# A change to a kernel

A Trainium2 kernel in Tile. Each change is traced through the code before it is run; then its result is given, and at the end why.

## The inputs

From the reference program:

~~~python
D_MODEL = 1024
BATCH = 1
SEQ = 256
DEPTH = 1
GRID_W = 64
CTX_LEN = 256
ATT_HEADS = 8
ATT_KV_HEADS = 2
ATT_GROUP = ATT_HEADS // ATT_KV_HEADS
ATT_HEAD_DIM = 64
ATT_WIDTH = ATT_HEADS * ATT_HEAD_DIM
ATT_KV_WIDTH = ATT_KV_HEADS * ATT_HEAD_DIM
WINDOW = 128
BLOCK = 128
ROPE_BASE = 10000.0
HG_WIDTH = D_MODEL // 2
HG_EXPAND = 128
HG_HEADS = HG_WIDTH // HG_EXPAND
CHUNK = 64
D_FF = 2816
N_MOD = 9
IN_WIDTH = ATT_WIDTH + 2 * ATT_KV_WIDTH + 5 * HG_WIDTH + 2 * D_MODEL
EPS = 1e-6
NEG_INF = -1e30
DEPTH_2 = 2
N_AB_LAYERS = (DEPTH_2 + 1) // 2
N_C_LAYERS = DEPTH_2 // 2
RW_HEADS = 8
RW_HEAD_DIM = 64
RW_DIM = RW_HEADS * RW_HEAD_DIM
DECAY_LORA = 64
ICLR_LORA = 64
GATE_LORA = 128
RW_COLS = 3 * RW_DIM + 2 * DECAY_LORA + 2 * ICLR_LORA + GATE_LORA
RW_SPLITS = (RW_DIM, 2 * RW_DIM, 3 * RW_DIM, 3 * RW_DIM + DECAY_LORA, 3 * RW_DIM + 2 * DECAY_LORA,
             3 * RW_DIM + 2 * DECAY_LORA + ICLR_LORA, 3 * RW_DIM + 2 * DECAY_LORA + 2 * ICLR_LORA)
def setup_inputs(seed=0):
    out = dict(first_inputs(seed))
    for name, value in second_inputs(seed + 1).items():
        if name != "x":
            out[name + "_2"] = value
    return out
def setup_inputs(seed=0):
    import zlib
    import numpy as np
    out = dict(_drawn_inputs(seed))
    spreads = {}
    factors = {'norm_pre': 3.459,
     'norm_post': 3.553,
     'attn_sink': 8.0,
     'hgrn_lb_bwd': 2.862,
     'hgrn_norm': 7.136,
     'norm1_g_2': 2.855,
     'rw_w2_2': 3.354,
     'rw_ln_w_2': 3.634,
     'rw_ln_b_2': 3.663,
     'mla_g_qa_2': 6.811,
     'mla_g_kva_2': 3.649,
     'mla_g_q_2': 8.0,
     'mla_g_k_2': 8.0,
     'gqa_g_q_2': 6.496,
     'gqa_g_k_2': 8.0}
    for name, (base, spread) in spreads.items():
        noise = np.random.default_rng([zlib.crc32(name.encode()), seed]).standard_normal(out[name].shape)
        drawn = base * np.exp(spread * noise) if base else spread * noise
        out[name] = jnp.asarray(drawn.astype(out[name].dtype))
    for name, factor in factors.items():
        out[name] = (out[name] * factor).astype(out[name].dtype)
    return out
~~~

## The kernel

This version passes the check below. Parts that the changes do not touch are left out, as marked.

~~~python
import contextlib
import itertools
import math
import numpy as np
import concourse.bass as bass
import concourse.tile as tile
from concourse import mybir
F32 = mybir.dt.float32
BF16 = mybir.dt.bfloat16
F32R = mybir.dt.float32r
I32 = mybir.dt.int32
U32 = mybir.dt.uint32
AF = mybir.ActivationFunctionType
OP = mybir.AluOpType
AX = mybir.AxisListType
PSUM = bass.MemoryType.PSUM
D = 1024
T = 256
FF = 2816
EPS = 1e-6
RW = 1920
NE = 16
LDEC = -math.exp(-0.5)
WBUFS = {"raw": 4, "hi": 2}
_MIX = ("ui", "li", "ls", "win0", "win1")
def _consts():
    i = np.arange(128)
    s, t = i[:, None], i[None, :]
    same = (s // 64) == (t // 64)
# ... lines 30 to 78 left out
    small = np.concatenate([16.0 - e, np.tile([4.0, 3.0, 2.0, 1.0], 1), np.zeros(12)]).astype(np.float32)
    small = np.broadcast_to(small, (128, 32)).copy()
    return names, {"k_tri": tri, "k_mix": mix, "k_lv": np.ascontiguousarray(lv, np.float32),
                   "k_hl": np.ascontiguousarray(hl, np.float32), "k_cs": cs, "k_small": small}
def _rep(ap, n, offset, cols):
    return bass.AP(tensor=ap.tensor, offset=ap.offset + offset, ap=[[0, n], [1, cols]])
class _HT:
    def __init__(self, net, nk, ntok, name, t=None):
        self.per = 1024 // ntok
        self.tiles = [[(t or net.t)(min(self.per, nk - k), ntok, dt=F32R, name=f"{name}_{z}") for k in range(0, nk, self.per)]
                      for z in "hl"]
    def part(self, z, k, c0, n):
        return self.tiles[z][k // self.per][:, k % self.per, c0:c0 + n]
    def pair(self, k, c0, n):
        return self.part(0, k, c0, n), self.part(1, k, c0, n)
    def both(self, k, nk, c0, n):
        a = k % self.per
        return [self.tiles[z][k // self.per][:, a:a + nk, c0:c0 + n] for z in (0, 1)]
class _Net:
    def __init__(self, tc, io, dbg=None):
        self.tc, self.nc, self.io, self.dbg = tc, tc.nc, io, dbg or {}
        self.slots = None
        self.fill = self.wx = None
        self.wn = {"raw": 0, "hi": 0}
    def pool(self, name, bufs=1, **kw):
        return self.tc.tile_pool(name=name, bufs=bufs, **kw)
    @contextlib.contextmanager
    def phase(self, name, **counts):
        with self.pool(name, reuse_waits="tile") as p:
            own = {k: (p, n) for k, n in dict(dict(q=4, b=8, f=8), **counts).items()}
            before, self.slots = self.slots, dict(dict(s=(self.small, 32), h=(self.small, 6)), **own)
            yield self.slots
            self.slots = before
    def within(self, slots, steps):
        while True:
            before, self.slots = self.slots, slots
            done = next(steps, self) is self
            self.slots = before
            if done:
                return
            yield
    def t(self, *shape, dt=F32, name="t"):
        n = int(np.prod(shape))
        for size, key in ((32, "s"), (128, "h"), (256, "q"), (520, "b"), (1024, "f")):
            if n <= size:
                p, bufs = self.slots[key]
                return p.tile([128, *shape], dt, name=name, tag="sl_" + key, bufs=bufs)
        raise ValueError(shape)
    def ht(self, nk, ntok, name, t=None):
        return _HT(self, nk, ntok, name, t)
    def rows(self, name):
        return [self.t(1024, name=f"{name}{i}") for i in range(2)]
    def acc(self, name="acc"):
        return self.ps.tile([128, 512], F32, name=name, tag="acc", bufs=4)
    def sm(self, name="sm"):
        return self.ps.tile([128, 512], F32, name=name, tag="sm", bufs=4)
    def dram(self, shape, dt, name):
        return self.tc.dram_tile(shape, dt, name=name)
    def dma(self, out, in_):
        return self.nc.sync.dma_start(out=out, in_=in_)
    def mm(self, out, lhsT, rhs, start=True, stop=True):
        self.nc.tensor.matmul(out, lhsT=lhsT, rhs=rhs, start=start, stop=stop)
    def mm3(self, out, l, r, start, stop):
        mm = self.nc.tensor.matmul
        mm(out, lhsT=l[0], rhs=r[0], start=start, stop=False)
        mm(out, lhsT=l[0], rhs=r[1], start=False, stop=False)
        mm(out, lhsT=l[1], rhs=r[0], start=False, stop=stop)
    def tr(self, out, in_):
        self.nc.tensor.transpose(out, in_, self.ident[:in_.shape[0], :in_.shape[0]])
    def act(self, out, in_, f=AF.Copy, **kw):
        self.nc.scalar.activation(out, in_, f, **kw)
    def cp(self, out, in_):
        self.nc.vector.tensor_copy(out=out, in_=in_)
    def tt(self, out, a, b, op, e=None):
        (e or self.nc.vector).tensor_tensor(out=out, in0=a, in1=b, op=op)
    def ts(self, out, a, s1, s2, op0, op1=None, e=None):
        kw = dict(op1=op1) if op1 is not None else {}
        (e or self.nc.vector).tensor_scalar(out=out, in0=a, scalar1=s1, scalar2=s2, op0=op0, **kw)
    def stt(self, out, a, s, b, op0, op1, **kw):
        self.nc.vector.scalar_tensor_tensor(out=out, in0=a, scalar=s, in1=b, op0=op0, op1=op1, **kw)
    def red(self, out, in_, op=OP.add):
        self.nc.vector.tensor_reduce(out=out, in_=in_, axis=AX.X, op=op)
    def split(self, parts, src, e=None):
        self.act(parts[0], src)
        self.tt(parts[1], src, parts[0], OP.subtract, e)
    def rsqrt(self, ss, n, eps):
        m = ss.shape[1]
        t, r = self.t(m, name="rs_t"), self.t(m, name="rs_r")
        self.ts(t, ss, 1.0 / n, eps, OP.mult, OP.add)
        self.tt(r, t, self.mhalf[:, :m], OP.pow, e=self.nc.gpsimd)
        return r
    def row_rms(self, x, n, eps=EPS):
        ss = self.t(1, name="rms_ss")
        self.act(self.junk[:, :n], x, AF.Square, accum_out=ss)
        return self.rsqrt(ss, n, eps)
    def diag(self, r):
        dg = self.t(128, name="diag")
        self.ts(dg, self.ident, r, None, OP.mult)
        return dg
    def w_pool(self, n, extra):
        self.wn[n] += 1
        base = WBUFS[n]
        if self.wx is None or self.wn[n] % (base + extra) < base:
            return self.wp, base
        return self.wx, extra
    def w_raw(self, a, b):
        p, n = self.w_pool("raw", 5)
        return p.tile([128, a, b], F32, name="w_raw", tag="w_raw", bufs=n)
    def w_split(self, raw, e=None):
        p, n = self.w_pool("hi", 1)
        parts = [p.tile([128, *raw.shape[1:]], F32R, name=f"w_{z}", tag=f"w_{z}", bufs=n) for z in ("hi", "lo")]
        self.split(parts, raw, e)
        return parts
    def w(self, ap, a, b, e=None):
        raw = self.w_raw(a, b)
        self.dma(raw, ap.rearrange("(k p) f -> p k f", p=128))
        return self.w_split(raw, e)
    def w_by(self, w, e):
        return lambda k0, kn, c0, n: self.w(w[k0 * 128:(k0 + kn) * 128, c0:c0 + n], kn, n, e)
    def w_cat(self, wg, wu):
        def load(k0, kn, c0, n):
            raw = self.w_raw(kn, 512)
            for i, w in enumerate((wg, wu)):
                self.dma(raw[:, :, i * 256:(i + 1) * 256], w[k0 * 128:(k0 + kn) * 128, :].rearrange("(k p) f -> p k f", p=128))
            return self.w_split(raw)
        return load
    def dump(self, name, ap):
        if name in self.dbg:
            self.dma(self.dbg[name], ap)
    def setup(self, es):
        nc, io = self.nc, self.io
        c = self.cpool = es.enter_context(self.pool("cpool"))
        self.ps = es.enter_context(self.pool("ps", space=PSUM))
        self.wp = es.enter_context(self.pool("wp"))
        self.small = es.enter_context(self.pool("small", reuse_waits="tile"))
        names, _ = _consts()
        tri = c.tile([128, len(names), 128], F32, name="tri")
# ... lines 216 to 218 left out
        self.ident_r = c.tile([128, 128], F32R, name="ident_r")
        self.cp(self.ident_r, self.ident)
        self.ksm = c.tile([128, 32], F32, name="ksm")
        self.dma(self.ksm, io["k_small"])
        self.mhalf = c.tile([128, 16], F32, name="mhalf")
        nc.gpsimd.memset(self.mhalf, -0.5)
        self.id64 = c.tile([128, 64], F32, name="id64")
        self.cp(self.id64[0:64], self.ident[0:64, 0:64])
        self.cp(self.id64[64:128], self.ident[64:128, 64:128])
        self.junk = c.tile([128, 1024], BF16, name="junk")
        self.rw = [c.tile([128, 8, 16], F32R, name=f"rw{z}") for z in "hl"]
        self.us_b, self.ones_b = [c.tile([128, 128], BF16, name=f"{n}_b") for n in ("us", "ones")]
        self.cp(self.us_b, self.k["us"])
        self.cp(self.ones_b, self.k["ones"])
        self.tokr = c.tile([128, 4, 2], BF16, name="tokr")
        self.vT = c.tile([128, 128], F32, name="vT")
# ... lines 235 to 259 left out
    def modulating(self):
        with self.pool("adp", side="right") as self.adp:
            self.biasr = self.adp.tile([128, 512], F32, name="biasr")
            self.nc.gpsimd.memset(self.biasr, 0.0)
            self.aT = [self.adp.tile([128, 8, 32], F32, name=f"aT{i}") for i in range(2)]
            for i, a in enumerate(self.aT):
                self.nc.vector.memset(a, 0.0)
                self.cp(a[:, :, 0:2], self.vT[:, i * 16:i * 16 + 16].rearrange("p (v k) -> p k v", v=2))
            yield
    def ada(self, pool, which, w, bias, boff, ncols, tag, groups):
        rows = self.dram([2, ncols], F32, f"ada_{tag}")
        for g in range((ncols + 2047) // 2048):
# ... lines 272 to 286 left out
            m = self.adp.tile([128, 512], F32, name="ada_m", bufs=1)
# ... lines 288 to 293 left out
            t = pool.tile([128, 4, 4, 2], F32, name=f"mt_{tag}{g}")
# ... lines 295 to 300 left out
    def tick(self, n=1):
        for _ in range(n):
            if self.fill is not None and next(self.fill, self) is self:
                self.fill = None
    def drain(self):
        while self.fill is not None:
            self.tick()
    def pre(self, groups, jshift, jscale, v, gcol):
        def mod_T(j):
            g, s = divmod(2 * j, 4)
            return groups[g][1][:, :, s:s + 2, v].rearrange("p b c -> p c b")
        gs, sh = self.t(8, name="pre_gs"), self.t(8, name="pre_sh")
        self.cp(sh.rearrange("p (c b) -> p c b", c=2), mod_T(jshift))
        self.stt(gs.rearrange("p (c b) -> p c b", c=2), mod_T(jscale), 1.0,
                 self.vT[:, gcol:gcol + 8].rearrange("p (c b) -> p c b", c=2), OP.add, OP.mult)
        return gs, sh
    def gate(self, groups, j, v, post=None, scale=1.0):
        out = self.t(1024, name="gate")
        rows = groups[0][0]
        self.dma(out, _rep(rows, 128, v * rows.shape[1] + j * 1024, 1024))
        if post is not None:
            gp = self.t(1024, name="gate_post")
            self.dma(gp, _rep(post[0], 128, post[1], 1024))
            self.stt(out, out, scale, gp, OP.mult, OP.mult)
        return out
    def norm_T(self, groups, name="h"):
        tiles, cols = [], []
        for xs, gs, sh in groups:
            c0 = len(tiles) * 128
            for x in xs:
                tiles.append((x, self.diag(self.row_rms(x, D))))
            cols.append((c0, len(tiles) * 128, gs, sh))
        n = len(tiles) * 128
        ht = self.ht(8, n, name)
        for kk in range(8):
            ps = self.sm()
            for i, (x, dg) in enumerate(tiles):
                self.mm(ps[:, i * 128:(i + 1) * 128], x[:, kk * 128:(kk + 1) * 128], dg)
            h = self.t(n, name="nt_h")
            hi, lo = ht.pair(kk, 0, n)
            for c0, c1, gs, sh in cols:
                if kk % 2:
                    self.act(h[:, c0:c1], ps[:, c0:c1], AF.Identity, scale=gs[:, kk:kk + 1], bias=sh[:, kk:kk + 1])
                else:
                    self.ts(h[:, c0:c1], ps[:, c0:c1], gs[:, kk:kk + 1], sh[:, kk:kk + 1], OP.mult, OP.add)
            if kk % 2:
                self.cp(hi, h)
                self.tt(lo, h, hi, OP.subtract)
            else:
                self.act(hi, h)
                self.tt(lo, h, hi, OP.subtract, self.nc.gpsimd)
        return ht
    def post(self, x, y, G):
        self.stt(y, y, self.row_rms(y, D), G, OP.mult, OP.mult)
        self.tt(x, x, y, OP.add)
    def gated_to(self, x, G):
        def use(i, c, n, ps):
            t = self.t(512, name="gt_t")
            self.tt(t[:, :n], ps[:, :n], G[:, c:c + n], OP.mult)
            self.tt(x[i][:, c:c + n], x[i][:, c:c + n], t[:, :n], OP.add, self.nc.gpsimd if i % 2 else None)
        return use
    def transpose_split(self, rows, nk, name):
        ht = self.ht(nk, 256, name)
        for k2 in range(0, nk, 2):
            ps = self.sm()
            for a in range(2):
                for i in range(2):
                    self.tr(ps[:, (a * 2 + i) * 128:(a * 2 + i + 1) * 128], rows(i, k2 + a))
            self.split(ht.both(k2, 2, 0, 256), ps.rearrange("p (a t) -> p a t", a=2))
        return ht
    def proj(self, ht, toks, w, K, chunks, use, kofs=0):
        kt = K // 128
        toks = [t if isinstance(t, tuple) else (ht, t) for t in toks]
        for grp in chunks:
            ps = {}
            step = max(1, min(kt, 1024 // max(n for _, n in grp)))
            for k0 in range(0, kt, step):
                kn = min(step, kt - k0)
                for c0, n in grp:
                    wt = w(k0, kn, c0, n) if callable(w) else self.w(w[k0 * 128:(k0 + kn) * 128, c0:c0 + n], kn, n)
                    for i, (src, tcol) in enumerate(toks):
                        if k0 == 0:
                            ps[i, c0] = self.acc()
                        for k in range(kn):
                            kk = k0 + k
                            self.mm3(ps[i, c0][:, :n], src.pair(kofs + kk, tcol, 128),
                                     (wt[0][:, k, :], wt[1][:, k, :]), kk == 0, kk == kt - 1)
            for c0, n in grp:
                for i in range(len(toks)):
                    use(i, c0, n, ps[i, c0])
    def to_rows(self, y):
        def use(i, c, n, ps):
            self.cp(y[i][:, c:c + n], ps[:, :n])
        return use
    def ffn512(self, ht, w_in, w_out, y):
        gsz = 4
        for g0 in range(0, 22, gsz):
# ... lines 398 to 419 left out
            for dh in range(2):
# ... lines 421 to 428 left out
                for t in range(4):
# ... lines 430 to 432 left out
                    else:
                        self.tt(d, d, po[t], OP.add)
    def ffn256(self, ht, w_in, w_out, y):
        for g0 in range(0, 22, 4):
            fs = range(g0, min(22, g0 + 4), 2)
# ... lines 438 to 454 left out
            for dh in range(2):
# ... lines 456 to 463 left out
                for t in range(2):
# ... lines 465 to 467 left out
                    else:
                        self.tt(d, d, po[t], OP.add)
    def attend(self, npair, q_of, k_of, v_of, nk, scale, o_t, ok, sink=None, mask=None):
        nkt = nk // 128
        for pr in range(npair):
# ... lines 473 to 506 left out
    def rope(self, out, x, cs, nh, hd, view=None):
        q = hd // 4
        a, b = self.t(nh, hd, name="ro_a"), self.t(nh, hd, name="ro_b")
        self.tt(a, x, cs[:, None, 0:hd].to_broadcast([128, nh, hd]), OP.mult)
        xv = x.rearrange("p h (g s q) -> p h g s q", g=2, s=2)
        bv = b.rearrange("p h (g s q) -> p h g s q", g=2, s=2)
        sv = cs[:, None, hd:2 * hd].rearrange("p o (g s q) -> p o g s q", g=2, s=2)
        for s in range(2):
            self.tt(bv[:, :, :, s, :], xv[:, :, :, 1 - s, :], sv[:, :, :, s, :].to_broadcast([128, nh, 2, q]), OP.mult)
        view = view or (lambda z: z)
        self.tt(out, view(a), view(b), OP.add)
    def head_norm(self, x, nh, hd, gain):
        t = self.t(nh, hd, name="hn_t")
        self.act(t, x, AF.Square)
        ss = self.t(nh, name="hn_ss")
        self.red(ss, t)
        r = self.rsqrt(ss, hd, EPS)
        self.tt(x, x, r[:, :, None].to_broadcast([128, nh, hd]), OP.mult)
        self.tt(x, x, gain[:, None, :].to_broadcast([128, nh, hd]), OP.mult)
# ... lines 526 to 544 left out
        lb, om = self.t(1024, name="lb"), self.t(1024, name="lb1")
# ... lines 546 to 548 left out
    def mixer1(self, ht):
# ... lines 550 to 554 left out
        lb, om = self.lower_bounds()
# ... lines 556 to 558 left out
        sq, hg, q, gs = [], [], [], []
        def use(i, c, n, ps):
            if c == 512:
                self.cp(kv[i], ps[:, :256])
            elif c in (1280, 1792):
                self.act(fz[i][:, c - 1280:c - 768], ps, AF.Sigmoid)
            elif c == 2304:
                self.cp(v[i], ps)
            elif c == 768:
                sq.append(self.t(512, name="sq"))
                self.act(sq[i], ps, AF.Silu)
            elif c == 0:
                q.append(self.t(512, name="aq"))
                self.cp(q[i], ps)
            elif c == 2816:
                hg.append(self.t(512, name="hgate"))
                self.act(hg[i], ps, AF.Silu)
            else:
                gs.append(self.t(512, name="gsig"))
                self.act(gs[-1], ps, AF.Sigmoid)
        self.proj(ht, (0, 128, 256, 384), w_in, D, [[(1280, 512)], [(1792, 512)], [(2304, 512)], [(512, 256)]], use)
        self.proj(ht, (0, 128), w_in, D, [[(768, 512), (2816, 512)], [(0, 512)], [(3328, 512), (3840, 512)], [(4352, 512), (4864, 512)]], use)
        def gsig(i, c):
            return gs[(c // 512) * 2 + i]
# ... lines 583 to 590 left out
        S = self.t(8, 128, name="hS")
# ... lines 592 to 611 left out
        def to_T(dst, rows, c0):
            for h2 in range(2):
                ps = self.sm()
                for h in range(2):
                    for i in range(2):
                        c = c0 + (2 * h2 + h) * 128
                        self.tr(ps[:, (h * 2 + i) * 128:(h * 2 + i + 1) * 128], rows[i][:, c:c + 128])
                self.act(dst[:, 2 * h2:2 * h2 + 2, :], ps.rearrange("p (h t) -> p h t", h=2))
# ... lines 620 to 648 left out
                    def half(z, u):
                        return z.rearrange("p h (n g) -> p (h n) g", g=2 * h)[:, :, u * h:(u + 1) * h]
# ... lines 651 to 704 left out
        ps = self.sm()
# ... lines 706 to 709 left out
        def mask(qt):
            return (128, self.k["win0"]) if qt == 0 else (0, self.k["win1"])
# ... lines 712 to 717 left out
        def use_a(i, c, n, ps):
            self.tt(mrg[i][:, c:c + n], ps[:, :n], gsig(i, c), OP.mult)
        def use_r(i, c, n, ps):
            t = self.t(512, name="mg_t")
            self.tt(t, ps[:, :n], gsig(i, 1024 + c), OP.mult)
            self.tt(mrg[i][:, c:c + n], mrg[i][:, c:c + n], t, OP.add)
# ... lines 724 to 731 left out
    def row(self, name, off, n):
        t = self.t(n, name="row")
        self.dma(t, _rep(self.io[name], 128, off, n))
        return t
    def ab_params(self, pool):
# ... lines 737 to 747 left out
        ps = self.sm()
        self.tr(ps[:, :128], vr)
        self.lv = pool.tile([128, 24, 64], BF16, name="lv")
        self.nc.gpsimd.dma_start(out=self.lv, in_=self.io["k_lv"])
        self.pc = pool.tile([128, 96], F32, name="pc")
# ... lines 753 to 761 left out
        self.rkb = pool.tile([128, 4, 128], F32, name="rkb")
        for c in range(4):
            self.ts(self.rkb[:, c, :], self.k["bo"], self.col("rw_r_k_2", c), None, OP.mult)
    def col(self, n, j):
        c = self.pcn[n] + j
        return self.pc[:, c:c + 1]
    def proj_T(self, ht, w, kt, blocks, use):
        for j in range(0, len(blocks), 2):
            pair = blocks[j:j + 2]
            ps = self.acc()
            for a, (c0, n) in enumerate(pair):
                wt = self.w(w[:, c0:c0 + n], kt, n, self.nc.gpsimd if a else None)
                for k in range(kt):
                    self.mm3(ps[:n, a * 256:(a + 1) * 256], (wt[0][:, k, :], wt[1][:, k, :]), ht.pair(k, 0, 256), k == 0, k == kt - 1)
            use(pair, ps.rearrange("p (a t) -> p a t", a=2))
    def head_sums(self, x):
        ps = self.sm()
        for i in range(2):
            for c in range(2):
                o = i * 4 + 2 * c
                self.mm(ps[:, o:o + 2], x[:, c, i * 128:(i + 1) * 128], self.k["bo"][:, 0:128:64])
        return ps[:, :8]
    def head_spread(self, r):
        rb = self.t(8, 64, name="hs_r")
        self.cp(rb, r[:, :, None].to_broadcast([128, 8, 64]))
        ps = self.sm()
        for c in range(2):
            for i in range(2):
                h = i * 4 + 2 * c
                o = c * 256 + i * 128
                self.mm(ps[:, o:o + 128], rb[:, h:h + 2, :].rearrange("p h d -> p (h d)"), self.ident)
        return ps.rearrange("p (a t) -> p a t", a=2)
    def mixer_ab(self, ht, keep, is_x, result):
# ... lines 795 to 798 left out
        def mixed(blocks, dst):
            def use(pair, ps):
                n = len(pair)
                pp, s = self.t(2, 258, name="ab_pp"), self.t(2, 256, name="ab_s")
                pool.memset(pp[:, :, 0:258:257], 0.0)
                self.act(pp[:, :n, 1:257], ps[:, :n, :])
                self.tt(s[:, :n], pp[:, :n, 0:256], pp[:, :n, 2:258], OP.add, e=pool)
                for a, (c0, _) in enumerate(pair):
                    b = c0 // 128
                    o = dst(b)
                    self.act(o, ps[:, a, :], scale=col(("rw_mu_2", -1.0), b))
                    self.stt(o, s[:, a], col(("rw_mu_2", 0.5), b), o, OP.mult, OP.add)
            self.proj_T(ht, w_in, 8, [(128 * b, 128) for b in blocks], use)
        LO = [self.t(256, name="ab_lo") for _ in range(3)]
# ... lines 813 to 820 left out
        for d in range(2):
            r = slice(64 * d, 64 * d + 64)
            b0 = self.row("rw_w0_2", d * 512, 512)
            for i in range(2):
# ... lines 825 to 828 left out
                self.act(sg[d, i], sg[d, i], AF.Sigmoid)
        om = self.ht(4, 256, "ab_om")
        orw = [self.ht(2, 256, "ab_orw") for _ in range(2)]
        r0, r1 = [self.rwkv(hf, mixed, LO, sg, a2, g2, keep, is_x, orw[hf]) for hf in range(2)]
        la = self.mla(ht, keep, is_x, om)
        for g in (r0, la, r1, r0):
            next(g)
        for n, r in ((5, r0), (9, r1)):
            for j, _ in enumerate(r):
                self.tick(2)
                if j % 2 == 0 and n:
                    n -= 1
                    next(la, None)
                    self.tick(1)
        for _ in la:
            self.tick(1)
        w_out = io["ab_w_out_2"][0]
        use = self.gated_to(*result())
        both = [[(0, 512), (512, 512)]]
        self.proj(om, (0, 128), w_out[512:1024], 512, both, use)
        for hf in range(2):
            self.proj(orw[hf], (0, 128), w_out[256 * hf:256 * hf + 256], 256, both, use)
    def rwkv(self, hf, mixed, LO, sg, a2, g2, keep, is_x, orw):
        nc, lv, col = self.nc, self.lv, self.col
        pool = nc.gpsimd
        K, R, V = [self.t(2, 256, name=f"ab_{n}") for n in "KRV"]
        blk = [2 * hf, 2 * hf + 1]
        mixed([4 + b for b in blk] + blk + [8 + b for b in blk], lambda b: (R, K, V)[b // 4][:, b % 2, :])
        yield
        aT = []
        for d in range(2):
# ... lines 860 to 872 left out
        ps = self.head_spread(rr)
        for b, c in enumerate(blk):
            self.stt(kk[:, b, :], K[:, b, :], col("rw_k_k_2", c), ps[:, b, :], OP.mult, OP.mult)
        def ch(z):
            return z.rearrange("p c (k t) -> p c k t", k=4)
# ... lines 878 to 909 left out
        self.tt(ks, ks, R, OP.mult, e=pool)
        def v8(z):
            return z.rearrange("p (x t) -> p x t", x=8)
        def mk(d, l, kept):
            return lv[:, 12 * kept + 6 * d + l, None, :].to_broadcast([128, 8, 64])
        GG = {}
# ... lines 916 to 949 left out
        Y = self.t(2, 256, name="ab_Y")
        seen = set()
        heads = [(2 * c + p, slice(64 * p, 64 * p + 64), c) for c in range(2) for p in range(2)]
        def v2(z):
            return z[:, :128].rearrange("p (c t) -> p c t", c=2)
        for step in range(4):
            for d in range(2):
# ... lines 957 to 959 left out
                SC = self.t(4, 128, name="ab_SC")
# ... lines 961 to 968 left out
                UV = self.t(4, 64, name="ab_UV")
# ... lines 970 to 975 left out
                if not last:
                    ST = self.t(4, 64, name="ab_ST")
# ... lines 978 to 981 left out
                Z = keep.get(("Z", d, hf))
# ... lines 983 to 996 left out
                if not last:
# ... lines 998 to 1000 left out
                    Zn = self.zp.tile([128, 2, 64], F32, name=f"ab_Z{d}{hf}", bufs=2)
# ... lines 1002 to 1021 left out
        ps = self.sm()
# ... lines 1023 to 1027 left out
        ps = self.sm()
# ... lines 1029 to 1046 left out
    def mla(self, ht, keep, is_x, om):
# ... lines 1048 to 1053 left out
        kr = []
        def use(pair, ps):
            for a, (c0, n) in enumerate(pair):
                j = (c0 - RW) // 128
                if j == 5:
                    kt = self.t(256, name="la_kt")
                    self.act(kt[0:32], ps[0:32, a, :])
                    p2 = self.sm()
                    for i in range(2):
                        self.tr(p2[:, i * 32:(i + 1) * 32], kt[0:32, i * 128:(i + 1) * 128])
                    kr.append(self.t(2, 32, name="la_kr"))
                    self.cp(kr[0], p2[:, :64].rearrange("p (i d) -> p i d", i=2))
                    continue
                sq, f = self.t(256, name="la_sq"), self.t(256, name="la_f")
                self.act(sq, ps[:, a, :], AF.Square)
                p2 = self.sm()
                for i in range(2):
                    self.mm(p2[:, i:i + 1], sq[:, i * 128:(i + 1) * 128], self.k["ones"][:, 0:1])
                self.cp(pst[:, :, j:j + 1], p2[:, 0:2].rearrange("p (i o) -> p i o", i=2))
                z, b = (0, j) if j < 3 else (1, j - 3)
                g = col(("mla_g_qa_2", "mla_g_kva_2")[z], b)
                hi, lo = lat[z].pair(b, 0, 256)
                self.act(hi, ps[:, a, :], scale=g)
                self.ts(f, ps[:, a, :], g, None, OP.mult)
                self.tt(lo, f, hi, OP.subtract)
# ... lines 1079 to 1089 left out
        vv = [self.t(8, 64, name="mla_v") if is_x else self.zp.tile([128, 8, 64], F32, name=f"mla_v{i}") for i in range(2)]
        def use_q(i, c, n, ps):
            self.act(qs[i].rearrange("p h d -> p (h d)")[:, c:c + n], ps[:, :n], scale=rr[:, i, 0:1])
        def use_kv(i, c, n, ps):
            pv_ = ps.rearrange("p (h d) -> p h d", h=4)
            h0 = c // 128
            self.act(ks[i][:, h0:h0 + 4, 0:64], pv_[:, :, 0:64], scale=rr[:, i, 1:2])
            self.ts(vv[i][:, h0:h0 + 4, :], pv_[:, :, 64:128], rr[:, i, 1:2], None, OP.mult)
# ... lines 1098 to 1113 left out
        kTn = [self.t(4, 256, name="mla_kT") if is_x else self.zp.tile([128, 4, 256], F32, name=f"mla_kT{z}") for z in range(2)]
# ... lines 1115 to 1134 left out
        nk = 256 * len(keep["kT"])
        keys = {}
        def k_of(h):
            if nk == 256:
                return kTn[h // 4][0:96, h % 4, :]
            if h not in keys:
                t = keys[h] = self.t(512, name="mla_kk")
                for z in range(2):
                    nc.gpsimd.tensor_copy(out=t[0:96, z * 256:(z + 1) * 256], in_=keep["kT"][z][h // 4][0:96, h % 4, :])
            return keys[h][0:96, :]
        yield from self.attend(4, lambda h, qt: qT[h // 4][0:96, h % 4, qt * 128:(qt + 1) * 128], k_of,
                    lambda h, kt: keep["v"][kt][:, h, :], nk, 96 ** -0.5, om, 0)
    def gqa(self, ht, hc, x, G):
        nc, io = self.nc, self.io
        w = io["gqa_w_in_2"][0]
        gq, gk = self.row("gqa_g_q_2", 0, 64), self.row("gqa_g_k_2", 0, 64)
# ... lines 1151 to 1154 left out
        v = [self.t(4, 64, name="gq_v") for _ in range(4)]
        def use(i, c, n, ps):
            pv = ps.rearrange("p (h d) -> p h d", h=8)
            if c < 1024:
                self.cp(q[i][c // 512], pv)
            else:
                self.cp(k[i], pv[:, 0:4])
                self.act(v[i], pv[:, 4:8])
# ... lines 1163 to 1171 left out
        both = [(ht, 0), (ht, 128), (hc, 0), (hc, 128)]
        def norm(xs, nh):
            ss = self.t(len(xs) * nh, name="gq_ss")
            for j, x in enumerate(xs):
                sq = self.t(nh, 64, name="gq_sq")
                self.act(sq, x, AF.Square)
                self.red(ss[:, j * nh:(j + 1) * nh], sq)
            r = self.rsqrt(ss, 64, EPS)
            for j, x in enumerate(xs):
                self.tt(x, x, r[:, j * nh:(j + 1) * nh, None].to_broadcast([128, nh, 64]), OP.mult)
# ... lines 1182 to 1217 left out
        def rows(h):
            b = 64 * ((h // 4) % 2)
            return slice(b, b + 64)
# ... lines 1221 to 1224 left out
    def route(self, ht, n, then):
# ... lines 1226 to 1232 left out
        ps = self.sm()
# ... lines 1234 to 1245 left out
        self.red(gs.rearrange("p t g -> p (t g)"), pr, OP.max)
        def first(oh, vals, m, order):
            kv = key[:, :, :m]
            self.red(mx, vals, OP.max)
            self.tt(kv, vals, mx[:, :, None].to_broadcast([128, n, m]), OP.is_equal)
            self.tt(kv, kv, order[:, None, :].to_broadcast([128, n, m]), OP.mult)
            self.red(mx, kv, OP.max)
            self.tt(oh, kv, mx[:, :, None].to_broadcast([128, n, m]), OP.is_equal)
# ... lines 1254 to 1271 left out
        return ohs, ws
    def gated(self, ht, toks, wg, wu, wd, use, t=None, late=False, e=None):
        t = t or self.t
        got = {}
        def use1(i, c, n, ps):
            got[i] = ps
        self.proj(ht, toks, self.w_cat(wg, wu), D, [[(0, 512)]], use1)
        m = len(toks)
        a_t = self.ht(2, m * 128, "ga_a", t)
        rows = []
        for i in range(m):
            s, a = t(256, name="ga_s"), t(256, name="ga_m")
            self.act(s, got[i][:, :256], AF.Silu)
            self.tt(a, s, got[i][:, 256:], OP.mult)
            rows.append(a)
        yield
        for i in range(m):
            ps = self.sm()
            for f in range(2):
                self.tr(ps[:, f * 128:(f + 1) * 128], rows[i][:, f * 128:(f + 1) * 128])
            self.split(a_t.both(0, 2, i * 128, 128), ps[:, :256].rearrange("p (f t) -> p f t", f=2))
        if late:
            yield
        chunks = [[(0, 512), (512, 512)]] if m <= 2 else [[(0, 512)], [(512, 512)]]
        self.proj(a_t, [i * 128 for i in range(m)], self.w_by(wd, e), 256, chunks, use)
    def moe(self, l, xs, groups, gates, cap, full=None):
# ... lines 1298 to 1302 left out
        ht = self.norm_T(groups, "mo_ht")
# ... lines 1304 to 1330 left out
        ps = self.sm()
# ... lines 1332 to 1338 left out
        slot = [self.t(n, dt=I32, name="mo_slot") for _ in range(2)]
# ... lines 1340 to 1343 left out
        def pick_out(z):
# ... lines 1345 to 1362 left out
            if not pick:
                it = self.t(4 * nb, dt=I32, name="mo_idx")
                self.cp(it, pi[:, :4 * nb])
                idx.extend(it[:, c:c + 1] for c in range(4 * nb))
        pick_out(0)
        def find_slots():
            if full is not None:
                pf = self.sm()
                for j in range(n):
                    self.mm(pf[:, :16], self.ones_b, mk[:, j, :], j == 0, j == n - 1)
                self.red(full, pf[:, :16], OP.max)
            for j in range(2):
                self.tt(ohs[j], ohs[j], rk, OP.mult)
                self.red(sf, ohs[j])
                self.cp(slot[j], sf)
        G = []
        def use_shared(i, c, w_, p):
            if not G:
                G.extend(gates())
            self.gated_to(xs, G[i])(i, c, w_, p)
        shared = self.gated(ht, [i * 128 for i in range(n)], io["shared_w_gate_2"][l], io["shared_w_up_2"][l],
                            io["shared_w_down_2"][l], use_shared, late=True)
        def own(*shape, dt=F32, name="t"):
            return self.wx.tile([128, *shape], dt, name=name, bufs=4 if pick and name[:4] == "mo_e" else 2)
        t = own if nb == 1 else self.t
        ets = {}
        def expert(e):
            if not pick:
                ets[e] = self.ht(8, cap, "mo_e", t)
            elif e % 2 == 0:
                ets[e] = ets[e + 1] = self.ht(8, 256, "mo_e", t)
                for k0 in range(0, 8, 2):
                    for j, part in enumerate(ets[e].both(k0, 2, 0, 256)):
                        ps = self.sm()
                        for k in range(2):
                            c = slice((k0 + k) * 128, (k0 + k + 1) * 128)
                            for i in range(n):
                                self.mm(ps[:, k * 256:(k + 1) * 256], rows[i][j][:, c],
                                        hots[e // 4, i][:, e % 4:e % 4 + 2, :].rearrange("p e t -> p (e t)"), i == 0, i == n - 1)
                        (self.cp if j else self.act)(part, ps.rearrange("p (k t) -> p k t", k=2))
            et = ets.pop(e)
            for b in range(0 if pick else nb):
                hg = t(1024, name="mo_hg")
                nc.gpsimd.indirect_dma_start(out=hg, out_offset=None, in_=hd,
                                             in_offset=bass.IndirectOffsetOnAxis(ap=idx[e * nb + b], axis=0))
                kn = min(4, et.per)
                for k0 in range(0, 8, kn):
                    ps = self.sm()
                    for k in range(kn):
                        self.tr(ps[:, k * 128:(k + 1) * 128], hg[:, (k0 + k) * 128:(k0 + k + 1) * 128])
                    self.split(et.both(k0, kn, b * 128, 128), ps[:, :kn * 128].rearrange("p (k t) -> p k t", k=kn))
            yield
            yr = [t(1024, name="mo_yr") for _ in range(nb)]
            def use(i, c, n_, p):
                (self.act if c else self.cp)(yr[i][:, c:c + n_], p[:, :n_])
            cols = [e % 2 * 128] if pick else [b * 128 for b in range(nb)]
            yield from self.gated(et, cols, io["moe_w_gate_2"][l, e], io["moe_w_up_2"][l, e],
                                  io["moe_w_down_2"][l, e], use, t, e=nc.gpsimd if e < NE - 2 else None)
            for b in range(nb):
                nc.scalar.dma_start(out=yd[e * cap + b * 128:e * cap + (b + 1) * 128, :], in_=yr[b])
# ... lines 1423 to 1431 left out
        else:
            live = [shared]
            for e in range(NE + 2):
                if e < NE:
                    live.append(expert(e))
                if e < NE and e % 4 == 1 and e < 13:
                    pick_out(e // 4 + 1)
                if e == 2:
                    live.remove(shared)
                    find_slots()
                for g in live[::-1]:
                    if next(g, self) is self:
                        live.remove(g)
        for _ in shared:
            pass
        for i in range(n):
            t = self.t(1024, name="mo_t")
            for j in range(2):
                yg = self.t(1024, name="mo_yg")
                nc.gpsimd.indirect_dma_start(out=yg, out_offset=None, in_=yd,
                                             in_offset=bass.IndirectOffsetOnAxis(ap=slot[j][:, i:i + 1], axis=0))
                if j == 0:
                    self.act(t, yg, scale=ws[j][:, i:i + 1])
                else:
                    self.stt(t, yg, ws[j][:, i:i + 1], t, OP.mult, OP.add)
            self.tt(t, t, G[i], OP.mult, e=nc.gpsimd if i >= 2 else None)
            self.tt(xs[i], xs[i], t, OP.add)
    def run(self, out):
        nc, io = self.nc, self.io
        with contextlib.ExitStack() as es:
            self.setup(es)
            rp = es.enter_context(self.pool("rp"))
            save = self.dram([4, 128, D], F32, "save")
            def load(n, p, name):
                ts_ = [p.tile([128, 1024], F32, name=f"{name}{i}") for i in range(2)]
                for i in range(2):
                    self.dma(ts_[i], io[n][0, i * 128:(i + 1) * 128, :])
                return ts_
            x = load("x", rp, "x")
            mods2 = es.enter_context(self.pool("mods2"))
            m2 = [[], []]
            def ada2(l, mods):
                return self.ada(mods, 1, io["ada_w_2"][l], io["ada_b_2"], l * 6 * D, 6 * D, f"b{l}", m2[l])
            with self.pool("mods1", side="right") as mods1:
# ... lines 1476 to 1478 left out
                def pre1(j, v):
                    return self.pre(m1, 3 * j, 3 * j + 1, v, n0 + 8 * j)
                def gate1(j, v, sc):
                    return self.gate(m1, 3 * j + 2, v, (io["norm_post"], j * D), sc)
                with self.pool("rc", side="right") as rc:
                    xc = load("ctx", rc, "xc")
                    with self.modulating(), self.phase("p1", f=20, b=8):
# ... lines 1486 to 1492 left out
                        for v, ts_ in ((0, x), (1, xc)):
                            G = gate1(0, v, 0.5)
                            for i in range(2):
                                self.post(ts_[i], y[2 * v + i], G)
                    for i in range(2):
                        self.dump(f"x1{i}", x[i])
                        self.dump(f"c1{i}", xc[i])
                    with self.phase("p2", f=16, b=22):
                        ht = self.norm_T([(x,) + pre1(1, 0), (xc,) + pre1(1, 1)])
                        y = self.mixer1(ht)
                        G = gate1(1, 0, 1.0)
                        for i in range(2):
                            self.post(x[i], y[i], G)
                            self.dump(f"x2{i}", x[i])
                n1, n2 = self.vcol["norm1_g_2"], self.vcol["norm2_g_2"]
                def pre2(l, j, v):
                    return self.pre(m2[l], 3 * j, 3 * j + 1, v, (n1, n2)[j] + 8 * l)
                def gate2(l, j, v):
                    return self.gate(m2[l], 3 * j + 2, v)
                keep = {}
                zp = contextlib.ExitStack()
                self.zp = zp.enter_context(self.pool("zp"))
                with self.phase("abp", b=0, f=0, q=0):
                    self.ab_params(self.zp)
                for i in range(2):
                    self.dma(save[i], x[i])
                with self.phase("p3", s=8, h=2, q=2, f=4, b=6) as p3:
                    ht = self.norm_T([(x,) + pre1(2, 0)])
                    self.fill = self.within(p3, self.ffn256(ht, io["ffn2_w_in"][0], io["ffn2_w_out"][0], x))
                    with self.phase("ab1", f=10, b=20, q=8):
                        def ctx2():
                            ts_ = self.rows("c")
                            for i in range(2):
                                self.dma(ts_[i], io["ctx_2"][0, i * 128:(i + 1) * 128, :])
                            return ts_
                        xc = []
                        def result():
                            xc.extend(ctx2())
                            return xc, gate2(0, 0, 1)
# ... lines 1532 to 1536 left out
                    G = gate1(2, 0, 0.5)
# ... lines 1538 to 1551 left out
            xc = [rp.tile([128, 1024], F32, name=f"c{i}") for i in range(2)]
            for i in range(2):
                self.dma(xc[i], save[2 + i])
            full = rp.tile([128, 2], F32, name="full")
            self.rest(pre2, gate2, x, xc, out, (128, 128), full)
            with self.phase("flag"):
                m, mi = self.t(1, name="fl_m"), self.t(1, dt=I32, name="fl_i")
                self.red(m, full, OP.max)
                self.cp(mi, m)
                fullest = nc.values_load(mi[0:1, 0:1], min_val=0, max_val=4 * 128)
                with self.tc.If(fullest > 128):
                    for i, t in enumerate(x + xc):
                        self.dma(t, save[i])
                    self.rest(pre2, gate2, x, xc, out, (512, 256))
    def rest(self, pre2, gate2, x, xc, out, caps, full=None):
        u = "" if full is not None else "z"
        first = full is not None
        with self.phase("mo0" + u, **(dict(f=11, b=7, q=3) if first else dict(f=24, b=6, q=3))), \
                (self.pool("wx0", reuse_waits="tile") if first else contextlib.nullcontext()) as self.wx:
            def gates(l, vs):
                for v in vs:
                    g = gate2(l, 1, v)
                    yield g
                    yield g
            self.moe(0, x + xc, [(x,) + pre2(0, 1, 0), (xc,) + pre2(0, 1, 1)], lambda: gates(0, (0, 1)), caps[0],
                     full[:, 0:1] if full is not None else None)
            for i in range(2):
                self.dump(f"m0x{i}", x[i])
                self.dump(f"m0c{i}", xc[i])
        self.wx = None
        with self.phase("gq" + u, f=18, b=16, q=18):
            self.gqa(self.norm_T([(x,) + pre2(1, 0, 0)]), self.norm_T([(xc,) + pre2(1, 0, 1)]), x, gate2(1, 0, 0))
            for i in range(2):
                self.dump(f"l1{i}", x[i])
        with self.phase("mo1" + u, **(dict(f=9, b=10) if first else dict(f=18, b=6))), \
                (self.pool("wx1", reuse_waits="tile") if first else contextlib.nullcontext()) as self.wx:
            self.moe(1, x, [(x,) + pre2(1, 1, 0)], lambda: gates(1, (0,)), caps[1], full[:, 1:2] if full is not None else None)
        self.wx = None
        for i in range(2):
            self.dma(out[0, i * 128:(i + 1) * 128, :], x[i])
_INS = ["x", "c", "ctx", "c_ctx", "w_ada", "b_ada", "norm_pre", "norm_post", "ffn1_w_in", "ffn1_w_out",
        "ffn2_w_in", "ffn2_w_out", "mix_w_in", "attn_sink", "hgrn_lb_fwd", "hgrn_lb_bwd", "hgrn_norm",
        "w_o_attn", "w_o_hgrn", "w_out", "c_2", "ctx_2", "c_ctx_2", "ada_w_2", "ada_b_2", "norm1_g_2",
        "norm2_g_2", "ab_w_in_2", "ab_w_out_2", "rw_mu_2", "rw_w0_2", "rw_w2_2", "rw_a0_2", "rw_a2_2",
        "rw_k_k_2", "rw_k_a_2", "rw_r_k_2", "rw_g2_2", "rw_ln_w_2", "rw_ln_b_2", "mla_g_qa_2",
        "mla_w_q_up_2", "mla_g_kva_2", "mla_w_kv_up_2", "mla_g_q_2", "mla_g_k_2", "gqa_w_in_2",
        "gqa_w_out_2", "gqa_g_q_2", "gqa_g_k_2", "router_w_2", "router_b_2", "moe_w_gate_2", "moe_w_up_2",
        "moe_w_down_2", "shared_w_gate_2", "shared_w_up_2", "shared_w_down_2"]
def kernel(**inputs):
    import concourse.bacc as bacc
    from concourse.bass_utils import run_bass_kernel_spmd
    nc = bacc.Bacc("TRN2", target_bir_lowering=False, num_devices=1)
# ... lines 1604 to 1606 left out
    for name, a in data.items():
        arrays[f"in_{name}"] = a
        io[name] = nc.dram_tensor(f"in_{name}", a.shape, mybir.dt.from_np(a.dtype), kind="ExternalInput").ap()
    out = nc.dram_tensor("out_0", (1, T, D), F32, kind="ExternalOutput").ap()
# ... lines 1611 to 1615 left out
~~~

## The check

Each version is built for the chip and then run in the instruction-level simulator with its race detector on. The run must end, and the outputs must be finite and agree with the reference within bounds. A version can fail by a data race, a semaphore race, a deadlock, NaN or inf, wrong values, a read of memory that it has not written, or a refusal by the build. The simulator fills memory that was never written with NaN and refuses most reads of bytes that still belong to an earlier tile. Tile gives a tile its slot at its first write; tiles of one tag take their slots in the order in which the code first writes them, while other ready work may be reordered; a deadlock over slots is found when the kernel is built.

## Change 1, to the kernel above

~~~diff
--- before.py
+++ after.py
@@ -94,6 +94,12 @@
     def both(self, k, nk, c0, n):
         a = k % self.per
         return [self.tiles[z][k // self.per][:, a:a + nk, c0:c0 + n] for z in (0, 1)]
+class _Cat:
+    def __init__(self, *parts):
+        self.k = [(h, k) for h, nk in zip(parts[::2], parts[1::2]) for k in range(nk)]
+    def pair(self, k, c0, n):
+        h, k = self.k[k]
+        return h.pair(k, c0, n)
 class _Net:
     def __init__(self, tc, io, dbg=None):
         self.tc, self.nc, self.io, self.dbg = tc, tc.nc, io, dbg or {}
@@ -182,7 +188,7 @@
             return self.wp, base
         return self.wx, extra
     def w_raw(self, a, b):
-        p, n = self.w_pool("raw", 5)
+        p, n = self.w_pool("raw", 3)
         return p.tile([128, a, b], F32, name="w_raw", tag="w_raw", bufs=n)
     def w_split(self, raw, e=None):
         p, n = self.w_pool("hi", 1)
@@ -314,8 +320,9 @@
         self.stt(gs.rearrange("p (c b) -> p c b", c=2), mod_T(jscale), 1.0,
                  self.vT[:, gcol:gcol + 8].rearrange("p (c b) -> p c b", c=2), OP.add, OP.mult)
         return gs, sh
-    def gate(self, groups, j, v, post=None, scale=1.0):
-        out = self.t(1024, name="gate")
+    def gate(self, groups, j, v, post=None, scale=1.0, out=None):
+        if out is None:
+            out = self.t(1024, name="gate")
         rows = groups[0][0]
         self.dma(out, _rep(rows, 128, v * rows.shape[1] + j * 1024, 1024))
         if post is not None:
@@ -357,7 +364,7 @@
         def use(i, c, n, ps):
             t = self.t(512, name="gt_t")
             self.tt(t[:, :n], ps[:, :n], G[:, c:c + n], OP.mult)
-            self.tt(x[i][:, c:c + n], x[i][:, c:c + n], t[:, :n], OP.add, self.nc.gpsimd if i % 2 else None)
+            self.tt(x[i][:, c:c + n], x[i][:, c:c + n], t[:, :n], OP.add)
         return use
     def transpose_split(self, rows, nk, name):
         ht = self.ht(nk, 256, name)
@@ -843,11 +850,8 @@
         for _ in la:
             self.tick(1)
         w_out = io["ab_w_out_2"][0]
-        use = self.gated_to(*result())
-        both = [[(0, 512), (512, 512)]]
-        self.proj(om, (0, 128), w_out[512:1024], 512, both, use)
-        for hf in range(2):
-            self.proj(orw[hf], (0, 128), w_out[256 * hf:256 * hf + 256], 256, both, use)
+        self.proj(_Cat(om, 4, orw[0], 2, orw[1], 2), (0, 128), lambda k0, kn, c0, n: self.w(
+            w_out[(k0 + 4) % 8 * 128:((k0 + 4) % 8 + kn) * 128, c0:c0 + n], kn, n), D, [[(0, 512)], [(512, 512)]], self.gated_to(*result()))
     def rwkv(self, hf, mixed, LO, sg, a2, g2, keep, is_x, orw):
         nc, lv, col = self.nc, self.lv, self.col
         pool = nc.gpsimd
@@ -1378,7 +1382,7 @@
         G = []
         def use_shared(i, c, w_, p):
             if not G:
-                G.extend(gates())
+                G.extend(gates(tail))
             self.gated_to(xs, G[i])(i, c, w_, p)
         shared = self.gated(ht, [i * 128 for i in range(n)], io["shared_w_gate_2"][l], io["shared_w_up_2"][l],
                             io["shared_w_down_2"][l], use_shared, late=True)
@@ -1386,6 +1390,10 @@
             return self.wx.tile([128, *shape], dt, name=name, bufs=4 if pick and name[:4] == "mo_e" else 2)
         t = own if nb == 1 else self.t
         ets = {}
+        def tail(name, bufs):
+            if self.tails is None:
+                return self.t(1024, name="mo_" + name)
+            return self.tails.tile([128, 1024], F32, name="mo_" + name, bufs=bufs)
         def expert(e):
             if not pick:
                 ets[e] = self.ht(8, cap, "mo_e", t)
@@ -1445,16 +1453,16 @@
         for _ in shared:
             pass
         for i in range(n):
-            t = self.t(1024, name="mo_t")
+            t = tail("t", 2)
             for j in range(2):
-                yg = self.t(1024, name="mo_yg")
+                yg = own(1024, name="mo_hg") if self.tails and i < 2 and j == 0 else tail("yg", 2)
                 nc.gpsimd.indirect_dma_start(out=yg, out_offset=None, in_=yd,
                                              in_offset=bass.IndirectOffsetOnAxis(ap=slot[j][:, i:i + 1], axis=0))
                 if j == 0:
                     self.act(t, yg, scale=ws[j][:, i:i + 1])
                 else:
                     self.stt(t, yg, ws[j][:, i:i + 1], t, OP.mult, OP.add)
-            self.tt(t, t, G[i], OP.mult, e=nc.gpsimd if i >= 2 else None)
+            self.tt(t, t, G[i], OP.mult)
             self.tt(xs[i], xs[i], t, OP.add)
     def run(self, out):
         nc, io = self.nc, self.io
@@ -1507,8 +1515,8 @@
                 n1, n2 = self.vcol["norm1_g_2"], self.vcol["norm2_g_2"]
                 def pre2(l, j, v):
                     return self.pre(m2[l], 3 * j, 3 * j + 1, v, (n1, n2)[j] + 8 * l)
-                def gate2(l, j, v):
-                    return self.gate(m2[l], 3 * j + 2, v)
+                def gate2(l, j, v, out=None):
+                    return self.gate(m2[l], 3 * j + 2, v, out=out)
                 keep = {}
                 zp = contextlib.ExitStack()
                 self.zp = zp.enter_context(self.pool("zp"))
@@ -1566,26 +1574,29 @@
     def rest(self, pre2, gate2, x, xc, out, caps, full=None):
         u = "" if full is not None else "z"
         first = full is not None
-        with self.phase("mo0" + u, **(dict(f=11, b=7, q=3) if first else dict(f=24, b=6, q=3))), \
+        with (self.pool("tails", reuse_waits="tile", side="right") if first else contextlib.nullcontext()) as self.tails, \
+                self.phase("mo0" + u, **(dict(f=10, b=7, q=3) if first else dict(f=24, b=6, q=3))), \
                 (self.pool("wx0", reuse_waits="tile") if first else contextlib.nullcontext()) as self.wx:
-            def gates(l, vs):
+            def gates(l, vs, tail):
                 for v in vs:
-                    g = gate2(l, 1, v)
+                    g = gate2(l, 1, v, tail("G", len(vs)))
                     yield g
                     yield g
-            self.moe(0, x + xc, [(x,) + pre2(0, 1, 0), (xc,) + pre2(0, 1, 1)], lambda: gates(0, (0, 1)), caps[0],
+            self.moe(0, x + xc, [(x,) + pre2(0, 1, 0), (xc,) + pre2(0, 1, 1)], lambda tail: gates(0, (0, 1), tail), caps[0],
                      full[:, 0:1] if full is not None else None)
             for i in range(2):
                 self.dump(f"m0x{i}", x[i])
                 self.dump(f"m0c{i}", xc[i])
-        self.wx = None
-        with self.phase("gq" + u, f=18, b=16, q=18):
-            self.gqa(self.norm_T([(x,) + pre2(1, 0, 0)]), self.norm_T([(xc,) + pre2(1, 0, 1)]), x, gate2(1, 0, 0))
+        self.wx = self.tails = None
+        with self.phase("gq" + u, f=17, b=14, q=16):
+            with self.tc.high_priority(offset=100):
+                ht = self.norm_T([(x,) + pre2(1, 0, 0)])
+            self.gqa(ht, self.norm_T([(xc,) + pre2(1, 0, 1)]), x, gate2(1, 0, 0))
             for i in range(2):
                 self.dump(f"l1{i}", x[i])
         with self.phase("mo1" + u, **(dict(f=9, b=10) if first else dict(f=18, b=6))), \
                 (self.pool("wx1", reuse_waits="tile") if first else contextlib.nullcontext()) as self.wx:
-            self.moe(1, x, [(x,) + pre2(1, 1, 0)], lambda: gates(1, (0,)), caps[1], full[:, 1:2] if full is not None else None)
+            self.moe(1, x, [(x,) + pre2(1, 1, 0)], lambda tail: gates(1, (0,), tail), caps[1], full[:, 1:2] if full is not None else None)
         self.wx = None
         for i in range(2):
             self.dma(out[0, i * 128:(i + 1) * 128, :], x[i])
~~~

### Trace

1. Hunks, in order:
 - `_Cat`: a list of (ht, k) with a `pair` method.
 - `w_raw`: `wx` slots for tag `w_raw` go from 5 to 3.
 - `gate`: optional `out` tile.
 - `gated_to`: the add into `x[i]` always runs on Vector.
 - `mixer_ab` end: three `proj` calls become one over K = 1024, with two one-chunk groups.
 - `moe`: `gates(tail)`; new `tail`; `t`, `yg` and G come from pool `tails`; two gathers use `own(... "mo_hg")`; the last gate multiply moves to Vector.
 - `run`: `gate2` passes `out`.
 - `rest`: pool `tails` on the right side; `mo0` f 11→10; `gq` f 18→17, b 16→14, q 18→16; `high_priority` around one `norm_T`.

2. `_Cat(om, 4, orw[0], 2, orw[1], 2)`: `zip(parts[::2], parts[1::2])` gives (om,4), (orw0,2), (orw1,2), so `self.k` has 8 entries: om 0..3, orw0 0..1, orw1 0..1. In `proj`, `kt` = 8 and `step = max(1, min(8, 1024 // 512))` = 2.
 - k0 = 0: (0+4)%8 = 4, weight rows 512:768, against om 0,1.
 - k0 = 2: 6, rows 768:1024, om 2,3.
 - k0 = 4: 0, rows 0:256, orw0.
 - k0 = 6: 2, rows 256:512, orw1.

 The removed calls paired `om` with `w_out[512:1024]` and `orw[hf]` with `w_out[256 * hf:256 * hf + 256]`, so the pairing is identical. No pair crosses a tile boundary, since every step of 2 lies inside one `_HT`. `toks` are ints and become `(ht, t)` with the `_Cat`, of which only `src.pair` is used; `_Cat` has that.

3. PSUM in that projection: each group is one chunk by two tokens, so two `acc` tiles of four; `[128, 512]` F32 is one whole bank. `kk == 0` starts each bank once and `kk == kt - 1` ends it at kk = 7, 24 matmuls per bank. The Trainium skill's PSUM page warns that a second start in a bank × quadrant spoils an open group; here one group owns each bank. Could the second group (column 512) meet its slots still held? It takes the other two `acc` slots, and the first two are freed by `use`.

4. `use` now runs once per (i, c) with the full sum and adds `ps * G` to `x[i]` once. By distributivity this equals the three former adds, up to rounding. `self.gated_to(*result())` is still evaluated before `proj` begins, so the row and gate tiles come before the `gt_t` tiles as before. `om` and `orw` are now both read until the second group. Does a later tile of their tags get written in between? Only `gt_t` (tag `sl_b`) does; its readers are ready Vector operations, and before the change `orw[1]` also outlived the earlier `gt_t` tiles. The middle of `mixer_ab` is partly left out.

5. `tail` is defined after `shared = self.gated(...)`. Is it unbound when `use_shared` runs? `gated` is a generator; nothing in it runs until it is stepped, after `tail`'s def. `self.tails` is set by the `with ... as self.tails` in `rest` before `moe`. For the fallback `nullcontext()` gives None; before `mo1`, `self.wx = self.tails = None`. In those cases `tail` returns `self.t(1024, ...)`, tag `sl_f`, exactly the former tag and order.

6. `gates(l, vs, tail)` calls `tail("G", len(vs))`: in `mo0` two G tiles on two slots, each yielded twice, so G has 4 entries for n = 4. `gate` sees `out` not None and fills it by DMA over all 1024 columns before any read. No third G is ever requested.

7. Tail loop of `mo0`, slots by hand.
 - i = 0: `t` slot 0, first `yg` is `mo_hg` from `wx`, second from `mo_yg` slot 0.
 - i = 1: `t` slot 1, `mo_hg`, `mo_yg` slot 1.
 - i = 2: `t` waits for tile 0, released by `self.tt(xs[i], xs[i], t, OP.add)`; both `yg` come from `mo_yg`, after the `stt` readers of the earlier ones.
 - i = 3: likewise.

 Each wait points at earlier work that needs no later slot. Does `mo_hg` add a tag? `expert` already allocates `mo_hg` by `own` with bufs 2 where `pick` is false; `pick` is set in left-out lines. Shape and dtype are equal. The gather writes every partition of `yg` through `slot[j]`, as before.

8. `mo0` with f = 10. `ht` at 512 tokens has per = 2, so four tiles for each of h and l: 8 slots. Two remain for the left-out work in `moe`. `ga_a` for m = 4 is `ht(2, 512)`, two tiles, first written after the gate/up projection has read `ht`. G, `t` and `yg` no longer draw on `sl_f`. Formerly G's two tiles did, with three beyond `ht`; one slot gone against two long-lived tiles gone. The left-out rows writer cannot be counted.

9. Space, `mo0`. Tails: 3 tags × 2 × 4096 = 24,576 bytes. Phase: 10×4096 + 7×2048 + 3×1024 = 58,368. `wx`: raw 3×4096 = 12,288; hi and lo 8,192; `mo_e` h and l 16,384; `mo_hg` 8,192; `mo_yr` 8,192; `ga_a`, `ga_s`, `ga_m` 8,192; sum 61,440. Total 144,384 bytes above the common pools.

 For comparison, p3 with ab1 and zp, all open at once and untouched: p3 256 + 1,024 + 2,048 + 16,384 + 12,288 = 32,000; ab1 40,960 + 20×2,080 (41,600) + 8,192 = 90,752; zp `lv` 3,072, `pc` 384, `rkb` 2,048, Z 4,096, `mla_v` 4,096, `mla_kT` 8,192 = 21,888. Total 144,640, plus mods1 and left-out tiles. So the new `mo0` is 256 bytes under an existing peak over the same base pools, if `rp` is reserved whole. That is narrow, and it assumes the left-out lines give `mo0` no further tags. `mo1` and `gq` only shrink.

10. `w_raw` with `wx` at 3: `wn % 7 < 4` gives `wp` with 4, otherwise `wx` with 3. Each raw tile dies at its `split`, which waits on a hi/lo slot whose matmul readers come before it. No cycle follows as long as those readers get their `acc` slots.

11. `gq` slots. f: two `norm_T` at 256 tokens hold 4 tiles each = 8, the gate 1; q: v 4 tiles, k 4 if shaped alike, plus passing `nt_h`; b: q halves 4 if `[8, 64]`, plus scratch. Most of `gqa` and `attend` is left out, so 17, 14 and 16 cannot be proved enough; the printed part uses far fewer.

12. `high_priority` on `norm_T` of x: can it read x before the MoE add? x[0] and x[1] are written by `self.tt(xs[i], xs[i], t, OP.add)`, and Tile records that dependency whatever the priority. `sm`, `sl_q` and `junk` keep order by tag and by tracked access. `ht` is passed first to `gqa`, as in the former argument order, and the gate is still evaluated third.

13. Engine moves: the adds and multiplies on Vector read tiles that start at partition 0, so both SBUF inputs share a quadrant; `gt_t` is SBUF, and only one PSUM input occurs, in `ps * G`. Legal.

14. Weighing: no wrong index, no early read and no certain cycle was found. The chief doubts are a slot shortage in `gq` or `mo0` found at build, then the space margin. The riskiest new access is `mo_hg` reused in the tail; it is closed by the existing `mo_hg` tag, whose earlier tiles are released by the experts' transposes. A pass is expected.

Verdict before the run: it passes the check (chance of passing: 74 in 100).

### Result

The version passed the check.

## Why change 1 passed

A near version deadlocked:

~~~text
DeadlockException: Deadlock detected!
Tile gate_11458 (needed by I-11459, InstDMACopy from kernel.py::144) is waiting for a slot of tag 'sl_f' of pool 'p3' (bufs=4); all of that tag's slots are held by h_h_5852, h_h_5853, h_l_5854, h_l_5855.
Tile acc_11087 (needed by I-11088, InstMatmult from kernel.py::149) is waiting for a slot of tag 'acc' (without tag= or offset=, a tile's tag is its name) of pool 'ps' (bufs=4); all of that tag's slots are held by acc_11035, acc_11036, acc_11067, acc_11074.
[cut]
~~~

From that version to this one:

~~~diff
--- before.py
+++ after.py
@@ -852,5 +852,5 @@
         w_out = io["ab_w_out_2"][0]
         self.proj(_Cat(om, 4, orw[0], 2, orw[1], 2), (0, 128), lambda k0, kn, c0, n: self.w(
-            w_out[(k0 + 4) % 8 * 128:((k0 + 4) % 8 + kn) * 128, c0:c0 + n], kn, n), D, [[(0, 512), (512, 512)]], self.gated_to(*result()))
+            w_out[(k0 + 4) % 8 * 128:((k0 + 4) % 8 + kn) * 128, c0:c0 + n], kn, n), D, [[(0, 512)], [(512, 512)]], self.gated_to(*result()))
     def rwkv(self, hf, mixed, LO, sg, a2, g2, keep, is_x, orw):
         nc, lv, col = self.nc, self.lv, self.col
~~~

The easiest place to break was the merged projection in `mixer_ab`, which runs over K = 1024 with the `acc` tag's four slots. `[[(0, 512)], [(512, 512)]]` keeps it right: a group opens two accumulators, finishes four k steps, and `use` frees them before the next group opens.

The near version put both chunks in one group. Its ids fit `proj`: acc_11067 and acc_11074 lie six matmuls apart, so they are chunk 0's two tokens. acc_11087, after the next weight load, opens chunk 512. acc_11035 and acc_11036 are likely the suspended `ffn256` fill's; its acc lines are left out. Chunk 512 therefore found no slot.

`w_hi` and `w_lo` have two slots. Weights A (k0=0, c0) and C (k0=2, c0) pass through one; B and D, for chunk 512, then fill both. Chunk 0's k0=4 weights cannot load, so its accumulators never close. The fill and the `gate` waiting on the `h` tiles stay behind them.

The old first projection also used `both`, but over K = 512: C was its last step and closed chunk 0. The rule comes from the code's slot counts plus the message.

On a chip. No chip run of this version is shown, and a pass in the simulator leaves that open.

The trace in hindsight. The forecast was right. One clause proves false: step 3's "It takes the other two `acc` slots", since the code before the projection is the same in both versions and leaves two `acc` slots held. The numbers recount: 24 matmuls per bank, 144,384 against 144,640 bytes, 256 apart.

Step 3 asked the deciding question but closed it on a guess, "It takes the other two `acc` slots"; the near message shows two slots held outside the projection. What holds is that `use` frees the first group's pair. No step ran the two `w_hi` slots against two open chunks; step 10 treated only the `wx` case.

Steps 4, 8, 9 and 11 rest on left-out lines; the pass settles that the slots and space suffice in this build.

To carry over. When projections are merged into a longer contraction with several column chunks in one group, run the weight slots against the accumulator slots by hand, counting accumulators an interleaved generator may hold, and check that the first chunk can reach its last k step while another chunk is blocked.
